# A change to a kernel

A Trainium2 kernel in raw Bass for eight cores. Each change is traced through the code before it is run; then its result is given, and at the end why.

## The inputs

From the reference program:

~~~python
D_MODEL = 1024
BATCH = 1
SEQ = 1024
DEPTH = 1
HY_WIDTH = 768
HY_ORDER = 2
HY_SHORT_CONV = 3
HY_EMB_DIM = 33
HY_FILTER_HIDDEN = 64
HY_FAST_DECAY = 0.3
HY_SLOW_DECAY = 1.5
HY_DECAY_TARGET = 1e-2
HY_MOD_SHIFT = 0.0
HEAD_DIM = 64
HEADS_PER_GROUP = 8
DILATED_GROUPS = ((128, 1), (512, 4), (2048, 16))
N_GROUPS = 3
AT_HEADS = N_GROUPS * HEADS_PER_GROUP
AT_QKV = AT_HEADS * HEAD_DIM
AT_WIDTH = HEADS_PER_GROUP * HEAD_DIM
BAND_BLOCK = 64
NORM_EPS = 1e-6
NEG_INF = -1e30
IN_COLS = 3 * HY_WIDTH + HY_WIDTH + 3 * AT_QKV + AT_WIDTH + 2 * D_MODEL
kernel_name = 'hybrid_hyena_dilated_attn_encoder_block'
_drawn_inputs = setup_inputs
def setup_inputs(seed: int = 0) -> dict:
    key = jax.random.key(seed)
    ks = jax.random.split(key, 20)
    f32 = jnp.float32
    def nrm(k, shape, scale):
        return jax.random.normal(k, shape, f32) * scale
    return {
        'x': nrm(ks[0], (BATCH, SEQ, D_MODEL), 1.0),
        'norm_g': 1.0 + nrm(ks[1], (DEPTH, D_MODEL), 0.05),
        'w_in': nrm(ks[2], (DEPTH, D_MODEL, IN_COLS), D_MODEL ** -0.5),
        'b_in': nrm(ks[3], (DEPTH, IN_COLS), 0.02),
        'conv_w': nrm(ks[4], (DEPTH, HY_SHORT_CONV, 3 * HY_WIDTH), HY_SHORT_CONV ** -0.5),
        'conv_b': nrm(ks[5], (DEPTH, 3 * HY_WIDTH), 0.02),
        'hf_w1': nrm(ks[6], (DEPTH, HY_EMB_DIM, HY_FILTER_HIDDEN), HY_EMB_DIM ** -0.5),
        'hf_b1': nrm(ks[7], (DEPTH, HY_FILTER_HIDDEN), 0.02),
        'hf_w2': nrm(ks[8], (DEPTH, HY_FILTER_HIDDEN, HY_FILTER_HIDDEN), HY_FILTER_HIDDEN ** -0.5),
        'hf_b2': nrm(ks[9], (DEPTH, HY_FILTER_HIDDEN), 0.02),
        'hf_w3': nrm(ks[10], (DEPTH, HY_FILTER_HIDDEN, HY_FILTER_HIDDEN), HY_FILTER_HIDDEN ** -0.5),
        'hf_b3': nrm(ks[11], (DEPTH, HY_FILTER_HIDDEN), 0.02),
        'hf_w4': nrm(ks[12], (DEPTH, HY_FILTER_HIDDEN, HY_ORDER * 2 * HY_WIDTH), 0.02),
        'hf_freq': 1.0 + nrm(ks[13], (DEPTH, HY_FILTER_HIDDEN), 0.05),
        'hy_skip': nrm(ks[14], (DEPTH, HY_ORDER, HY_WIDTH), 0.1),
        'q_norm_g': 1.0 + nrm(ks[15], (DEPTH, HEAD_DIM), 0.05),
        'k_norm_g': 1.0 + nrm(ks[16], (DEPTH, HEAD_DIM), 0.05),
        'w_hy_out': nrm(ks[17], (DEPTH, HY_WIDTH, D_MODEL), HY_WIDTH ** -0.5),
        'w_at_out': nrm(ks[18], (DEPTH, AT_WIDTH, D_MODEL), AT_WIDTH ** -0.5),
        'w_out': nrm(ks[19], (DEPTH, D_MODEL, D_MODEL), D_MODEL ** -0.5),
    }
def setup_inputs(seed=0):
    import zlib
    import numpy as np
    out = dict(_drawn_inputs(seed))
    spreads = {}
    factors = {'hf_b1': 4.566,
     'hf_b2': 4.061,
     'hf_b3': 3.887,
     'q_norm_g': 8.0,
     'k_norm_g': 8.0,
     'hf_freq': 2.681}
    for name, (base, spread) in spreads.items():
        noise = np.random.default_rng([zlib.crc32(name.encode()), seed]).standard_normal(out[name].shape)
        drawn = base * np.exp(spread * noise) if base else spread * noise
        out[name] = jnp.asarray(drawn.astype(out[name].dtype))
    for name, factor in factors.items():
        out[name] = (out[name] * factor).astype(out[name].dtype)
    return out
~~~

## The kernel

This version passes the check below. Parts that the changes do not touch are left out, as marked.

~~~python
from contextlib import ExitStack
import concourse.bass as bass
from concourse import mybir
F32 = mybir.dt.float32
F32R = mybir.dt.float32r
ACT = mybir.ActivationFunctionType
ALU = mybir.AluOpType
CORES = 8
P = 128
D = 1024
S = 1024
KT = D // P
HY = 768
HYT = HY // P
HD = 64
# ... lines 16 to 18 left out
PAIRS = 4
# ... lines 20 to 24 left out
NB_IN = 80
EPS = 1e-6
OWN_STEP = 4
# ... lines 28 to 31 left out
LEFT, RIGHT, OWN, CLASS = 0, 128, 256, 256
# ... lines 33 to 37 left out
NJ, NM = 8, 16
CH = 128
CHUNKS = HY // CH
class Arena:
    def __init__(self, nc, start, end):
        self.nc, self.at, self.end = nc, start, end
    def take(self, name, shape, dt=F32):
        n = 4
        for d in shape[1:]:
            n *= d
        t = self.nc.alloc_sbuf_tensor_at(name, shape, dt, offset=self.at)
        self.at += (n + 31) // 32 * 32
        assert self.at <= self.end, (name, self.at, self.end)
        return t
def sems(ctx, nc, *names):
    return [ctx.enter_context(nc.semaphore(n)) for n in names]
class Panels:
    ELEMS = 2048
    def __init__(self, ctx, nc, name, arena, sources, raw, more=None):
        self.sources = sources
        self.raw = [arena.take(f"{name}_raw{b}", [P, self.ELEMS]) for b in range(raw)]
        if more:
# ... lines 60 to 74 stand in the diff
            eng.wait_ge(self.low_done, u - self.n_raw + 1)
        src = self.sources[u]
        eng.dma_start(self.raw[b][:].rearrange("p (k n) -> p k n", k=src.shape[1]), src).then_inc(self.loaded[b], 16)
    def high(self, act, u, free=None):
# ... lines 79 to 91 stand in the diff
    def __init__(self, ctx, nc, io, at_raw, at_split):
        self.sources = [columns(io[name], 0, D, k, k + 2) for name, k1 in (("w_at_out", PAIRS), ("w_hy_out", HYT), ("w_out", KT)) for k in range(0, k1, 2)]
        size = 4 * Panels.ELEMS
        self.raw = [Arena(nc, at, at + size).take(f"wout_raw{b}", [P, Panels.ELEMS]) for b, at in enumerate(at_raw)]
        self.split = [Arena(nc, at, at + 2 * size).take(f"wout_split{b}", [P, 2, Panels.ELEMS], F32R) for b, at in enumerate(at_split)]
        self.loaded = sems(ctx, nc, "wout_loaded0", "wout_loaded1")
        self.high_done, self.low_done, self.used = sems(ctx, nc, "wout_high", "wout_low", "wout_used")
    def load(self, eng, u):
        if u >= 2:
            eng.wait_ge(self.low_done, u - 1)
        eng.dma_start(self.raw[u % 2][:].rearrange("p (k n) -> p k n", k=2), self.sources[u]).then_inc(self.loaded[u % 2], 16)
    def high(self, act, u):
        act.wait_ge(self.loaded[u % 2], 16 * (u // 2 + 1))
        if self.SLOT[u] in self.SLOT[:u]:
            act.wait_ge(self.used, u - self.SLOT[:u][::-1].index(self.SLOT[u]))
        act.activation(self.split[self.SLOT[u]][:, 0, :], self.raw[u % 2][:], ACT.Copy).then_inc(self.high_done, 1)
    def low(self, dve, u):
        dve.wait_ge(self.high_done, u + 1)
        split = self.split[self.SLOT[u]]
        dve.tensor_tensor(split[:, 1, :], self.raw[u % 2][:], split[:, 0, :].bitcast(F32), ALU.subtract).then_inc(self.low_done, 1)
    def part(self, u, which):
        return self.split[self.SLOT[u]][:, which, :].rearrange("p (k n) -> p k n", k=2)
def columns(w, first, width, k0=0, k1=None):
    return w.rearrange("(k p) n -> p k n", p=P)[:, k0:k1, first:first + width]
def token_sources(a, b):
    return [(a, t * P) if t * P < NAT_A else (b, t * P - NAT_A) for t in range(KT)]
def normalise(nc, ps, keep, arena, over, io):
    xa, xb = keep["xa"], keep["xb"]
    sq, cols_in, cols_p, eps, panels = keep["sq"], keep["cols_in"], keep["cols_p"], keep["eps"], keep["panels"]
# ... lines 121 to 126 left out
    with ExitStack() as ctx:
        x_in = sems(ctx, nc, *[f"x_in{t}" for t in range(KT)])
        gain_in, table_in, scale_in, rows_clear, rows_ready, cols_full, cols_kept, gains_ready = sems(
            ctx, nc, "gain_in", "table_in", "scale_in", "rows_clear", "rows_ready", "cols_full", "cols_kept", "gains_ready")
        eps_ready, squared, root_done, rstd_done, scaled, turned, x_high, x_low = sems(
            ctx, nc, "eps_ready", "squared", "root_done", "rstd_done", "x_scaled", "x_turned", "x_high", "x_low")
        bank = lambda t: ps[:, 2 * (t % 3):2 * (t % 3) + 2, :].rearrange("p a (k n) -> p (a k) n", n=P)
        with nc.Block() as block:
            @block.sync
            def _(sync):
                sync.dma_start(xt[:, 0, :], io["x_nat"][0:P, :]).then_inc(x_in[0], 16)
                sync.dma_start(gain[:], io["norm_g"][0].partition_broadcast(P)).then_inc(gain_in, 16)
# ... lines 139 to 143 left out
            def _(pool):
                pool.memset(eps[:], EPS).then_inc(eps_ready, 1)
                pool.dma_start(sq[:], io["squares"]).then_inc(table_in, 16)
                pool.memset(rows_in[:], 0.0).then_inc(rows_clear, 1)
                pool.memset(rows_p[:], 0.0).then_inc(rows_clear, 1)
                pool.dma_start(keep["q_gain"][:], io["q_scale"]).then_inc(scale_in, 16)
                pool.wait_ge(rows_clear, 2)
                pool.dma_start(rows_in[0:NB_IN, :], io["b_in"].rearrange("a (c p) -> (a c) p", p=P)).then_inc(rows_ready, 16)
# ... lines 152 to 159 left out
            def _(act):
                def square(t):
                    act.wait_ge(x_in[t], 16)
                    if t:
                        act.wait_ge(squared, t)
                    act.activation(ps[:, 6:8, :].rearrange("p a n -> p (a n)"), xt[:, t, :], ACT.Square,
                                   accum_out=stat[:, 0, t:t + 1]).then_inc(squared, 1)
                def root(t):
                    act.wait_ge(squared, t + 1)
                    act.activation(stat[:, 1, t:t + 1], stat[:, 0, t:t + 1], ACT.Sqrt, bias=eps[:], scale=1.0 / D).then_inc(root_done, 1)
                def high(t):
                    dst, col = tiles[t]
                    act.wait_ge(turned, t + 1)
                    act.activation(dst[0][:, :, col:col + P], bank(t), ACT.Copy).then_inc(x_high, 1)
# ... lines 174 to 186 left out
            def _(dve):
# ... lines 188 to 190 left out
                def scale(t):
                    dve.wait_ge(rstd_done, t + 1)
                    dve.scalar_tensor_tensor(xt[:, t, :], xt[:, t, :], stat[:, 2, t:t + 1], gain[:], ALU.mult, ALU.mult).then_inc(scaled, 1)
                def low(t):
                    dst, col = tiles[t]
# ... lines 196 to 214 left out
                dve.tensor_scalar(keep["q_gain"][:], keep["q_gain"][:], cols_p[:, ROW_QG:ROW_QG + 1], None, ALU.mult).then_inc(gains_ready, 1)
            @block.tensor
            def _(pe):
                ident = sq[:, 0, :]
                pe.wait_ge(table_in, 16)
                for t in range(KT):
# ... lines 221 to 225 left out
                    last.then_inc(turned, 1)
# ... lines 227 to 229 left out
                pe.transpose(ps[:, 6, P:2 * P], rows_p[:], ident).then_inc(cols_full, 1)
# ... lines 231 to 236 left out
def hyena_in(nc, ps, keep, arena, later, io, v_tok, x1_tok):
    xa, xb, xe, panels = keep["xa"], keep["xb"], keep["xe"], keep["panels"]
    ident, cols_in, cols_p, h_t, x2g = keep["sq"][:, 0, :], keep["cols_in"], keep["cols_p"], keep["h_t"], keep["x2g"]
# ... lines 240 to 249 left out
    eps = keep["eps"]
    FULL = 2 * HYT
    SIDES = 3 * HYT
    with ExitStack() as ctx:
        tok_out = sems(ctx, nc, "tok_out0", "tok_out1")
        proj_done, bank_free, z_clear, z_ready, conv_step, conv_done, turned, tok_ready = sems(
            ctx, nc, "proj_done", "bank_free", "z_clear", "z_ready", "conv_step", "conv_done", "turned", "tok_ready")
        xe_in0, xe_in1, gain_in, xe_by_act, xe_by_dve, xe_turned = sems(
            ctx, nc, "xe_in0", "xe_in1", "gain_ext_in", "xe_by_act", "xe_by_dve", "xe_turned")
        xe_in = (xe_in0, xe_in1)
        mask_in, mlp_clear, mlp_in, mlp_prod, mlp_step, mlp_done = sems(
            ctx, nc, "mask_in", "mlp_clear", "mlp_in", "mlp_prod", "mlp_step", "mlp_done")
        with nc.Block() as block:
            @block.sync
            def _(sync):
# ... lines 265 to 269 left out
                for h in range(2):
                    sync.dma_start(gain[h][:], io["norm_g"][0][512 * h:512 * h + 512].partition_broadcast(P)).then_inc(gain_in, 16)
# ... lines 272 to 277 left out
            def _(pool):
# ... lines 279 to 283 left out
                for e in range(2):
                    pool.dma_start(h_t[64 * e:64 * e + 33, :], io["z_t"][:, e * S:(e + 1) * S]).then_inc(mlp_in, 16)
                    for n, name in enumerate(("hf_w1", "hf_w2", "hf_w3")):
                        w = io[name]
                        pool.dma_start(hw[64 * e:64 * e + w.shape[0], n, 64 * e:64 * e + HD], w).then_inc(mlp_in, 16)
                for n in range(FULL):
                    pool.wait_ge(tok_ready, n + 1)
                    dst = (v_tok, x1_tok)[n // HYT]
                    i = n % HYT
                    pool.dma_start(dst[i], tok[:, n % 2].rearrange("p j c -> p (j c)")).then_inc(tok_out[n % 2], 16)
# ... lines 294 to 296 left out
            def _(pe):
# ... lines 298 to 318 left out
                def turn(n):
# ... lines 320 to 322 left out
                    if n in MLP_AT:
                        pe.wait_ge(mlp_step, 7 * MLP_AT.index(n) + 1)
                    if n in EXT_AT:
                        pe.wait_ge(xe_by_dve, 4 * EXT_AT.index(n) + 4)
                    rows = zc[:, n % 2, :].rearrange("p (s j) -> p j s", j=NJ)
                    for j in range(NJ):
                        last = pe.transpose(ps[:, 4 + 2 * (n % 2) + j // 4, (j % 4) * P:(j % 4 + 1) * P], rows[:, j], ident)
                    last.then_inc(turned, 1)
# ... lines 331 to 356 left out
            def _(act):
                def evacuate(n):
                    act.wait_ge(proj_done, n + 1)
                    bias = cols_in[:, n:n + 1]
# ... lines 361 to 366 left out
                    act.activation(z[:, n % 2, 1:w + 1], src[:, 0:w], ACT.Identity, bias=bias).then_inc(z_ready, 1)
                    act.wait_ge(z_ready, n + 1)
                    act.sem_inc(bank_free, 1)
                def keep_tokens(n):
                    act.wait_ge(turned, n + 1)
                    if n >= 2:
                        act.wait_ge(tok_out[n % 2], 16 * (n // 2))
                    act.activation(tok[:, n % 2].rearrange("p j n -> p (j n)"),
                                   ps[:, 4 + 2 * (n % 2):6 + 2 * (n % 2), :].rearrange("p a n -> p (a n)"), ACT.Copy).then_inc(tok_ready, 1)
                def square_tile(i):
# ... lines 377 to 384 left out
                    act.activation(stat[:, 1, i:i + 1], stat[:, 0, i:i + 1], ACT.Sqrt, bias=eps[:], scale=1.0 / D).then_inc(xe_by_act, 1)
                def high_tile(i):
                    at = EXT_AT[i]
                    act.wait_ge(xe_turned, i + 1)
                    act.activation(xe[0][:, :, i * P:(i + 1) * P], ps[:, 4 + 2 * (at % 2):6 + 2 * (at % 2), :].rearrange("p a (k n) -> p (a k) n", n=P),
                                   ACT.Copy).then_inc(xe_by_act, 1)
# ... lines 391 to 406 left out
            def _(dve):
                def taps(n, out, sources, count):
                    tap = [cols_p[:, n + 18 * j:n + 18 * j + 1] for j in range(3)]
                    shift = cols_p[:, ROW_CONV_B + n:ROW_CONV_B + n + 1]
                    dve.tensor_scalar(out, sources[0], tap[0], shift, ALU.mult, ALU.add).then_inc(conv_step, 1)
                    dve.wait_ge(conv_step, count + 1)
                    dve.scalar_tensor_tensor(out, sources[1], tap[1], out, ALU.mult, ALU.add).then_inc(conv_step, 1)
                    dve.wait_ge(conv_step, count + 2)
                    dve.scalar_tensor_tensor(out, sources[2], tap[2], out, ALU.mult, ALU.add).then_inc(conv_done, 1)
                def convolve(n):
                    dve.wait_ge(z_ready, n + 1)
                    if n < FULL:
                        if n >= 2:
                            dve.wait_ge(turned, n - 1)
                        taps(n, zc[:, n % 2, :], [z[:, n % 2, j:j + S] for j in range(3)], 2 * n)
                    else:
# ... lines 423 to 425 left out
                        before = z[:, n % 2, 1 + LEFT:1 + LEFT + 1]
                        dve.tensor_tensor(before, before, mask[:], ALU.mult).then_inc(conv_step, 1)
# ... lines 428 to 445 left out
                def scale_tile(i):
# ... lines 447 to 450 left out
                    for h in range(2):
                        x = xt[:, i % 2, 512 * h:512 * h + 512]
                        dve.scalar_tensor_tensor(x, x, stat[:, 2, i:i + 1], gain[h][:], ALU.mult, ALU.mult).then_inc(xe_by_dve, 1)
                def low_tile(i):
                    at = EXT_AT[i]
                    dve.wait_ge(xe_by_act, 3 * i + 3)
                    dve.tensor_tensor(xe[1][:, :, i * P:(i + 1) * P], ps[:, 4 + 2 * (at % 2):6 + 2 * (at % 2), :].rearrange("p a (k n) -> p (a k) n", n=P),
                                      xe[0][:, :, i * P:(i + 1) * P].bitcast(F32), ALU.subtract).then_inc(xe_by_dve, 1)
                for n in range(SIDES):
                    if n % 2 == 0:
                        panels.low(dve, n // 2 + 1)
                    convolve(n)
                    if n + 1 in EXT_AT:
                        scale_tile(EXT_AT.index(n + 1))
                    if n in MLP_AT:
                        mlp_layer(MLP_AT.index(n))
                    if n in EXT_AT:
                        low_tile(EXT_AT.index(n))
def first_column(kind, g):
    return COL_QKV + ("q", "k", "v").index(kind) * 1536 + g * 512
VALUE_TILES = [(0, "a", P * t, P) for t in range(4)] + [(0, "a", 512, 64), (1, "e", CLASS, P), (1, "e", CLASS + P, 64),
# ... lines 472 to 483 stand in the diff
    return (COL_GATE_AT + 512 * n if kind == "gate" else first_column(kind, n)), 512
def in_panels(w):
    out = [columns(w, first, 256) for first in range(0, 3 * HY, 256)]
    for job, part in PANELS:
        first, width = job_columns(*ROW_JOBS[job])
        out.append(columns(w, first, width) if width == 256 else columns(w, first, width, 4 * part, 4 * part + 4))
    return out
def own_inputs(nc, ps, keep, arena, later, io, mix):
# ... lines 492 to 501 stand in the diff
        first_row.append(len(rows))
        if kind in "kv":
            rows += [(job, where, col, width, t) for t, (g, where, col, width) in enumerate(VALUE_TILES) if g == n]
        else:
            rows.append((job, "e", OWN, P, None))
    first_row.append(len(rows))
    kind_of = lambda i: ROW_JOBS[rows[i][0]][0]
# ... lines 509 to 546 stand in the diff
                return row_full, first_row[job + 1]
            return half_used, sum(part == 0 and ROW_JOBS[job][0] != "hy" for job, part in PANELS[:before + 1])
        with nc.Block() as block:
            @block.sync
            def _(sync):
                for u in range(U0 + panels.n_raw, UNTIL):
                    panels.load(sync, u)
                mix.load_early(sync, panels)
            @block.gpsimd
# ... lines 556 to 564 stand in the diff
                    job, part = PANELS[u - U0]
                    tiles, width = (KT, 256) if kind_of(i) == "hy" else (4, 512)
                    ends = kind_of(i) == "hy" or part == 1
                    if i == first_row[job]:
                        pe.wait_ge(panels.low_done, u + 1)
                    if part == 0 and i >= BANKS:
                        pe.wait_ge(row_kept, i - BANKS + 1)
                    _, where, col, n, _ = rows[i]
                    x = xa if where == "a" else xe
                    for k in range(tiles):
                        for wp, xp in SPLIT:
                            last = pe.matmul(ps[0:n, i % BANKS, 0:width], x[xp][:, 4 * part + k, col:col + n], panels.part(u, wp)[:, k, :],
                                             start=(part == 0 and k == 0 and wp == xp), stop=(ends and k == tiles - 1 and wp == 1))
                    if ends:
                        last.then_inc(row_full, 1)
                    elif i + 1 == first_row[job + 1]:
                        last.then_inc(half_used, 1)
                def turn(r):
                    n = rows[turned_rows[r]][3]
                    i = turned_rows[r]
                    if kind_of(i) == "hy":
                        pe.wait_ge(hy_done, ROW_JOBS[rows[i][0]][1] + 1)
                    else:
                        pe.wait_ge(normed, norm_rows.index(i) + 1)
                    if r >= 2:
                        if kind_of(turned_rows[r - 2]) == "k":
                            pe.wait_ge(k_kept, keys_until(r - 1))
# ... lines 592 to 598 stand in the diff
            @block.scalar
# ... lines 600 to 606 stand in the diff
                        act.wait_ge(row_kept, i + 1)
                        act.activation(g, g, ACT.Silu if n == 0 else ACT.Sigmoid).then_inc(gate_done, 1)
                    elif kind == "hy":
# ... lines 610 to 657 stand in the diff
                    dve.tensor_tensor(by_head, by_head, norm[0:w, r % RING, 2, :].unsqueeze(2).to_broadcast([w, HEADS, HD]), ALU.mult).then_inc(normed, 1)
                def turn(r):
# ... lines 660 to 672 stand in the diff
    return slice(4 * (j % 2) + j // 2, P, NJ)
class MixInputs:
    def __init__(self, ctx, nc, low, early, io, v_tok, x1_tok):
        self.io, self.v_tok, self.x1_tok = io, v_tok, x1_tok
        at_start = low.at
        self.filt = low.take("filter_mid", [P, NM, 2, CH])
        self.stage_f = low.take("stage_filter", [P, NJ, 2, 2, CH])
        self.spectra = low.take("spectra", [P, 3, 4, 2, 2 * CH])
        at_scores = low.at - 8 * N_KEYS
        at_spectra = low.at - 4 * 3 * 4 * 2 * 2 * CH
        at_folded = low.at
        self.folded = low.take("filter_folded", [P, 4, 2, 2, CH])
        self.dec = low.take("decay_chunk", [P, 4, 4, CH])
        at_tapped = low.at
        self.tapped = low.take("filter_taps", [P, 2, 2, 2, 2, CH])
        at_w4 = low.at
        self.w4 = low.take("w4_all", [P, 2, HY])
# ... lines 690 to 708 left out
        slot = 8 * Panels.ELEMS
# ... lines 710 to 717 left out
        self.dft_in, self.w4_in, self.zero_in, self.v_in, self.x1_in, self.dist_in = sems(ctx, nc, "dft_in", "w4_in", "zero_in", "v_in", "x1_in", "dist_in")
        self.dec_in = sems(ctx, nc, *[f"dec_in{n}" for n in range(4)])
# ... lines 720 to 725 left out
    def load_early(self, eng, panels):
        last = len(panels.sources)
        eng.wait_ge(panels.low_done, last - 2)
        eng.dma_start(self.w4z[0:HD], self.io["w4_zero"]).then_inc(self.zero_in, 16)
        eng.dma_start(self.w4z[HD:HD + 1], self.io["hy_skip"].rearrange("a o c -> a (o c)")).then_inc(self.zero_in, 16)
# ... lines 731 to 733 left out
        for d in range(2):
            eng.dma_start(self.w4[64 * d:64 * d + HD], self.io["hf_w4"].rearrange("k (o d c) -> k d o c", o=2, d=2)[:, d]).then_inc(self.w4_in, 16)
# ... lines 736 to 915 left out
def step_counts():
    order, nth, seen = {}, {}, {}
    def count(*step):
# ... lines 919 to 925 left out
WHOLE = [t for t in range(NV) if VALUE_TILES[t][3] == P]
SHORT = [t for t in range(NV) if VALUE_TILES[t][3] < P]
def attend_and_mix(ctx_all, nc, ps, keep, high, mix, io, out_rows, stored):
    k_t, q_t, val, at_gate, ident, stat = keep["k_t"], keep["q_t"], keep["val"], keep["at_gate"], keep["sq"][:, 0, :], keep["stat"]
# ... lines 930 to 946 left out
    panels = OutPanels(ctx_all, nc, io, (mix.at_raw, at_stage), mix.at_split + [at_mid_t, mix.at_late])
# ... lines 948 to 956 left out
    slots = lambda n: slice(2 * (n % 2), 2 * (n % 2) + 2)
# ... lines 958 to 963 left out
    with ExitStack() as ctx:
        zero_full, zero_ready, taps_full, row_cleared, taps_ready, folded_ready, f_full, f_kept, k_full, k_kept = sems(
# ... lines 966 to 998 left out
        with nc.Block() as block:
            @block.sync
            def _(sync):
# ... lines 1002 to 1005 left out
                def gate():
# ... lines 1007 to 1054 left out
                do = dict(gate=gate, taps=taps, second=second, first=first, inverse=inverse, filter=filter, spectrum=spectrum, load=load, store=store)
# ... lines 1056 to 1058 left out
            def _(pool):
# ... lines 1060 to 1074 left out
                do = dict(taps=taps, first=first, inverse=inverse, filter=filter)
                all_steps(lambda name, *a: do[name](*a) if name in do else None)
            @block.tensor
            def _(pe):
                def score(e):
                    rows, pair = slice(64 * (e % 2), 64 * (e % 2) + 64), e // 2
# ... lines 1081 to 1088 left out
                def turn(e):
# ... lines 1090 to 1092 left out
                    for at, t in enumerate(WHOLE + SHORT):
                        n = VALUE_TILES[t][3]
                        bank, slot = (4 + at // 4, at % 4) if n == P else (6, at - len(WHOLE))
# ... lines 1096 to 1250 left out
                def own(c):
# ... lines 1252 to 1275 left out
                def up(u, *half_of):
                    job = (panels.AT, panels.HY, panels.OUT)[int(u >= panels.HY[0]) + int(u >= panels.OUT[0])]
# ... lines 1278 to 1310 left out
                do = dict(up=up, turn_merged=turn_merged, score=score, turn=turn, weigh=weigh, out=out, zero=zero_taps, taps=taps, filter=filter, spectrum=spectrum, first=first,
# ... lines 1312 to 1314 left out
            def _(act):
# ... lines 1316 to 1319 left out
                def turn(e):
# ... lines 1321 to 1346 left out
                def first(c, o, n):
# ... lines 1348 to 1352 left out
                    act.activation(stages[o][:, 4 * n:4 * n + 4].rearrange("p j h c -> p h j c"),
                                   ps[:, first_bank(c, o, n):first_bank(c, o, n) + 2, :].rearrange("p h (j c) -> p h j c", j=4), ACT.Copy).then_inc(d_kept, 1)
                def inverse(c, s):
# ... lines 1356 to 1360 left out
                    act.activation(mid_t[:, 8 * s:8 * s + 8].rearrange("p (m h) c -> p h m c", h=2),
                                   ps[:, 6:8, :].rearrange("p h (m c) -> p h m c", m=4), ACT.Copy).then_inc(i_kept, 1)
                def own(c):
# ... lines 1364 to 1366 left out
                    act.activation(own_rows[:].rearrange("p (h a) n -> p h (a n)", h=2), ps[:, 6:8, 0:2 * CH], ACT.Copy).then_inc(own_kept, 1)
                def own_last(c):
                    act.wait_ge(y_ready, c + 1)
                    act.activation(y_high[:, c, :], y_own[:], ACT.Copy).then_inc(y_high_done, 1)
                def high(u):
# ... lines 1372 to 1383 left out
                def turn_merged(h):
                    act.wait_ge(m_turned, h + 1)
                    act.activation(m_high[:, 4 * h:4 * h + 4, :].rearrange("p k n -> p (k n)"), ps[:, 6 + h, :], ACT.Copy).then_inc(m_high_done, 1)
                do = dict(high=high, turn_merged=turn_merged, score=score, turn=turn, out=out, filter=filter, spectrum=spectrum, first=first, inverse=inverse, own=own, own_last=own_last)
                all_steps(lambda name, *a: do[name](*a) if name in do else None)
            @block.vector
            def _(dve):
                def score(e):
# ... lines 1392 to 1399 left out
                    dve.tensor_scalar(stat[:, 1, e:e + 1], stat[:, 0, e:e + 1], -HEAD_SLOPE ** (e + 1), None, ALU.mult).then_inc(neg_ready, 1)
                def turn(e):
# ... lines 1402 to 1405 left out
                def gate():
# ... lines 1407 to 1410 left out
                    dve.tensor_tensor(og[:].rearrange("p (e d) -> p e d", d=HD), ps[:, 7, :].rearrange("p (e d) -> p e d", d=HD),
                                      stat[:, 3, :].unsqueeze(2).to_broadcast([P, HEADS, HD]), ALU.mult).then_inc(o_ready, 1)
                    dve.wait_ge(o_ready, 1)
                    dve.tensor_tensor(og[:], og[:], at_gate[:], ALU.mult).then_inc(o_ready, 1)
# ... lines 1415 to 1418 left out
                def zero_taps(o):
# ... lines 1420 to 1422 left out
                    for i in range(ZERO_PARTS):
                        cols = slice(2 * CH * i, 2 * CH * (i + 1))
                        dve.tensor_tensor(zero[32 * i:32 * i + 1, o], ps[0:1, 0:2, :].rearrange("p a n -> p (a n)")[:, cols],
                                          w4z[HD:HD + 1, HY * o + 2 * CH * i:HY * o + 2 * CH * (i + 1)], ALU.add).then_inc(zero_ready, 1)
# ... lines 1427 to 1444 left out
                def second(c, o, g):
# ... lines 1446 to 1448 left out
                    if g == 0:
                        dve.wait_ge(k_kept, 8 * c + 8)
# ... lines 1451 to 1453 left out
                    dve.tensor_tensor(prod.rearrange("p (x k) n -> p x k n", x=2),
                                      ps[:, 4 + g % 2, :].rearrange("p (x n) -> p x n", x=2).unsqueeze(2).to_broadcast([P, 2, 2, 2 * CH]),
                                      spec.unsqueeze(1).to_broadcast([P, 2, 2, 2 * CH]), ALU.mult).then_inc(prod_done, 1)
                    dve.wait_ge(prod_done, at)
                    if o == 0:
                        dve.wait_ge(own_full, latest(("second", c, o, g), "own"))
# ... lines 1460 to 1462 left out
                    dve.tensor_tensor(ybuf[:, g, 1], prod[:, 1], prod[:, 2], ALU.add).then_inc(y_done, 1)
# ... lines 1464 to 1466 left out
                def last_product(c, n):
# ... lines 1468 to 1474 left out
                    dve.tensor_tensor(pairs(u), ps[:, bank:bank + 2, 0:2 * CH].rearrange("p b (a c) -> p b a c", a=2), pairs(x1),
                                      ALU.mult).then_inc(r_used, 1)
                def own_last(c):
# ... lines 1478 to 1480 left out
                    dve.tensor_tensor(y_own[:], ps[:, 5, 0:P], x2g[:, c, :], ALU.mult).then_inc(y_ready, 1)
# ... lines 1482 to 1485 left out
                def gate_at():
                    dve.wait_ge(panels.used, len(panels.AT))
                    dve.wait_ge(x_full, nth["second", CHUNKS - 1, 0, 3])
                    dve.tensor_tensor(merged[:], ps[:, 0:2, :].rearrange("p a n -> p (a n)"), gates[:, D:2 * D], ALU.mult).then_inc(at_gated, 1)
                def merge(h):
# ... lines 1491 to 1495 left out
                    dve.tensor_tensor(branch[:, cols], ps[:, 2 + h, :], gates[:, cols], ALU.mult).then_inc(branch_ready, 1)
                    dve.wait_ge(branch_ready, h + 1)
                    dve.tensor_tensor(merged[:, cols], merged[:, cols], branch[:, cols], ALU.add).then_inc(merged_ready, 1)
# ... lines 1499 to 1506 left out
                def store():
                    for h in range(2):
                        cols = slice(512 * h, 512 * h + 512)
                        dve.wait_ge(sum_full, h + 1)
                        dve.tensor_tensor(x_own[:, cols], ps[:, h, :], x_own[:, cols], ALU.add).then_inc(o_added, 1)
                do = dict(low=low, gate_at=gate_at, merge=merge, turn_merged=turn_merged, store=store, score=score, turn=turn, gate=gate, out=out, zero=zero_taps, taps=taps, second=second, last=last_product, own_last=own_last)
                all_steps(lambda name, *a: do[name](*a) if name in do else None)
def program(nc, io, out):
    v_tok = nc.dram_tensor("v_tok_d", (CHUNKS, P, NJ * CH), F32).ap()
    x1_tok = nc.dram_tensor("x1_tok_d", (CHUNKS, P, NJ * CH), F32).ap()
    end = nc.sbuf_usable_end
    end_in = (end - 4 * Panels.ELEMS) // 64 * 64
    with ExitStack() as ctx:
        [stored] = sems(ctx, nc, "stored")
        ps = ctx.enter_context(nc.psum_tensor("psum", [P, 8, 512], F32))
        base = (nc.sbuf_base + 63) // 64 * 64
        kept = Arena(nc, base, end)
        keep = {"sq": kept.take("squares_sb", [P, 2, P]), "cols_in": kept.take("cols_in", [P, NB_IN]),
                "cols_p": kept.take("cols_p", [P, ROWS_P]), "eps": kept.take("eps_sb", [P, 1]),
                "q_gain": kept.take("q_gain", [P, PAIRS]), "stat": kept.take("softmax_stat", [P, 4, HEADS]),
                "x2g": kept.take("x2_gated", [P, HYT, P]), "h_t": kept.take("h_t", [P, S])}
        written_later = kept.at
        keep |= {"o_parts": [kept.take(f"o_{n}", [P, PAIRS, P], F32R) for n in ("high", "low")],
                "y_parts": [kept.take(f"y_{n}", [P, HYT, P], F32R) for n in ("high", "low")]}
        main = Arena(nc, kept.at, end)
        start = main.at
        keep["xa"] = [main.take(f"xa_{n}", [P, KT, NAT_A], F32R) for n in ("high", "low")]
        at_ext = main.at
        keep["xe"] = [main.take(f"xe_{n}", [P, KT, EXT], F32R) for n in ("high", "low")]
        keep["panels"] = Panels(ctx, nc, "win", main, in_panels(io["w_in"]), 2, Arena(nc, end_in, end))
        after = main.at
        keep["xb"] = [main.take(f"xb_{n}", [P, KT, NAT_B], F32R) for n in ("high", "low")]
        normalise(nc, ps, keep, Arena(nc, main.at, end_in), Arena(nc, at_ext, after), io)
        hyena_in(nc, ps, keep, Arena(nc, main.at, end_in), Arena(nc, written_later, start), io, v_tok, x1_tok)
        own = Arena(nc, after, end_in)
        keep["mix"] = own.take("mixing_gates", [P, 2 * D])
# ... lines 1543 to 1551 stand in the diff
        attend_and_mix(ctx, nc, ps, keep, Arena(nc, after_gates, end), mix, io, out, stored)
def transform_tables():
    import math
    import numpy as np
    f32 = np.float32
    bq = np.arange(8)
    tau = 2.0 * np.pi
    a = np.arange(16)
    def times(j):
        return (64 * a[None, :] + 8 * bq[:, None] + j).reshape(-1)
    def inverse(k1, c, n):
        angle = tau * k1 * n / 2048.0
        sign = np.where((n // 64) % 2, -1.0, 1.0)
        return np.where(k1 > 0, np.where(c == 0, 2 * np.cos(angle), -2 * np.sin(angle)), np.where(c == 0, 1.0, sign)) / 2048.0
    col_b, col_c, col_m = (x.reshape(-1) for x in np.meshgrid(bq, np.arange(2), np.arange(8), indexing="ij"))
    m1 = np.zeros((8, 2, 128, 128))
    i2 = np.zeros((8, 2, 128, 128))
    for j in range(8):
# ... lines 1570 to 1598 left out
    rows = (8 * (2 * bb + c) + 4 * (jj % 2) + jj // 2).argsort()
# ... lines 1600 to 1636 left out
    pair = np.kron(np.eye(2), np.ones((64, 64)))
# ... lines 1638 to 1650 left out
def kernel(**inputs):
# ... lines 1652 to 1666 left out
    for core in range(CORES):
        back, r = divmod(core, OWN_STEP)
        x = given["x"][0][::-1] if back else given["x"][0]
        own = OWN_STEP * np.arange(S // OWN_STEP) + r
        rows = np.concatenate([np.maximum(own[:128] - 1, 0), own[:128] + 1, own])
# ... lines 1672 to 1679 left out
    io = {k[3:]: nc.dram_tensor(k, a.shape, _mybir.dt.from_np(a.dtype), kind="ExternalInput").ap() for k, a in maps[0].items()}
# ... lines 1681 to 1684 left out
    for core in range(CORES):
        back, r = divmod(core, OWN_STEP)
        own = OWN_STEP * np.arange(P) + r
        y[0, S - 1 - own if back else own] = results[core]["out_rows"]
    return y
~~~

## The check

Each version is built for the chip and then run in the instruction-level simulator with its race detector on. The run must end, and the outputs must be finite and agree with the reference within bounds. A version can fail by a data race, a semaphore race, a deadlock, NaN or inf, wrong values, a read of memory that it has not written, or a refusal by the build. The simulator fills memory that was never written with NaN and refuses most reads of bytes that still belong to an earlier tile.

## Change 1, to the kernel above

~~~diff
--- before.py
+++ after.py
@@ -60,15 +60,13 @@
             self.raw.append(more.take(f"{name}_raw{raw}", [P, self.ELEMS]))
         self.n_raw = len(self.raw)
         self.split = [arena.take(f"{name}_split{b}", [P, 2, self.ELEMS], F32R) for b in range(2)]
-        self.name, self.wide_from = name, len(sources)
+        self.split = [(t[:, 0, :], t[:, 1, :]) for t in self.split]
+        self.name, self.slots = name, PANEL_SLOTS
         self.loaded = sems(ctx, nc, *[f"{name}_loaded{b}" for b in range(self.n_raw)])
         self.high_done, self.low_done = sems(ctx, nc, f"{name}_high", f"{name}_low")
-    def widen(self, arena, first, count):
-        assert first % 2 == 0
-        self.wide_from = first
-        self.split += [arena.take(f"{self.name}_split{2 + b}", [P, 2, self.ELEMS], F32R) for b in range(count)]
-    def slot(self, u):
-        return self.split[u % 2 if u < self.wide_from else (u - self.wide_from) % len(self.split)]
+    def add_split(self, high, low):
+        at = len(self.split)
+        self.split.append(tuple(a.take(f"{self.name}_split{at}_{part}", [P, self.ELEMS], F32R)[:] for part, a in (("high", high), ("low", low))))
     def load(self, eng, u):
         b = u % self.n_raw
         if u >= self.n_raw:
@@ -79,13 +77,13 @@
         act.wait_ge(self.loaded[u % self.n_raw], 16 * (u // self.n_raw + 1))
         if free:
             act.wait_ge(*free)
-        act.activation(self.slot(u)[:, 0, :], self.raw[u % self.n_raw][:], ACT.Copy).then_inc(self.high_done, 1)
+        act.activation(self.split[self.slots[u]][0], self.raw[u % self.n_raw][:], ACT.Copy).then_inc(self.high_done, 1)
     def low(self, dve, u):
         dve.wait_ge(self.high_done, u + 1)
-        dve.tensor_tensor(self.slot(u)[:, 1, :], self.raw[u % self.n_raw][:], self.slot(u)[:, 0, :].bitcast(F32),
+        dve.tensor_tensor(self.split[self.slots[u]][1], self.raw[u % self.n_raw][:], self.split[self.slots[u]][0].bitcast(F32),
                           ALU.subtract).then_inc(self.low_done, 1)
     def part(self, u, which):
-        return self.slot(u)[:, which, :].rearrange("p (k n) -> p k n", k=self.sources[u].shape[1])
+        return self.split[self.slots[u]][which].rearrange("p (k n) -> p k n", k=self.sources[u].shape[1])
 class OutPanels:
     SLOT = (2, 0, 1, 2, 0, 1, 2, 3, 4)
     AT, HY, OUT = range(0, 2), range(2, 5), range(5, 9)
@@ -472,12 +470,18 @@
                                                           (2, "e", CLASS, P), (2, "e", CLASS + P, P)]
 NV = len(VALUE_TILES)
 KEY_COLUMNS = [0, 128, 256, 384, 512, 576, 704, 768, 896]
-ROW_JOBS = ([("k", 0), ("k", 1), ("hy", 0), ("v", 0), ("k", 2), ("q", 0), ("v", 1), ("q", 1), ("v", 2), ("hy", 1), ("q", 2), ("hy", 2)] +
-            [("gate", n) for n in range(5)])
-NATURAL_JOBS = 4
+ROW_JOBS = [("k", 0), ("q", 0), ("v", 0), ("q", 1), ("hy", 0), ("k", 1), ("q", 2), ("hy", 1), ("k", 2), ("gate", 0), ("v", 1), ("gate", 1),
+            ("hy", 2), ("v", 2), ("gate", 2), ("gate", 3), ("gate", 4)]
+LAST_NATURAL = ROW_JOBS.index(("v", 0))
 BASE_PANELS = 3 * HYT // 2
 PANELS = [(job, part) for job, (kind, _) in enumerate(ROW_JOBS) for part in range(1 if kind == "hy" else 2)]
-WIDE_FROM = BASE_PANELS + next(i for i, (job, _) in enumerate(PANELS) if job == NATURAL_JOBS)
+def panel_slots():
+    first = BASE_PANELS % 2
+    natural = PANELS.index((LAST_NATURAL, 1)) + 1
+    own = [(first, 2, 1 - first)[n % 3] for n in range(natural)]
+    old = sorted((0, 1), key=lambda b: max(n for n in range(natural) if own[n] == b))
+    return [u % 2 for u in range(BASE_PANELS)] + own + [(*old, 3, 4, 5)[n % 5] for n in range(len(PANELS) - natural)]
+PANEL_SLOTS = panel_slots()
 def job_columns(kind, n):
     if kind == "hy":
         return COL_GATE_HY + 256 * n, 256
@@ -492,10 +496,10 @@
     xa, xe, panels, ident, cols_p, eps = keep["xa"], keep["xe"], keep["panels"], keep["sq"][:, 0, :], keep["cols_p"], keep["eps"]
     k_t, q_t, val, x2g = keep["k_t"], keep["q_t"], keep["val"], keep["x2g"]
     RING, LAG = 4, 3
-    bias = arena.take("row_bias", [P, 512])
+    bias = [arena.take("row_bias_a", [P, 512]), later.take("row_bias_b", [P, 512])]
     norm = arena.take("qk_norm", [P, RING, 3, HEADS])
     raw = later.take("qk_rows", [P, RING, 512])
-    squares = later.take("qk_squares", [P, 512])
+    squares = ps[:, 5, :]
     gate_of = lambda n: keep["mix"][:, 512 * (n - 1):512 * n] if n else keep["at_gate"][:]
     rows, first_row = [], []
     for job, (kind, n) in enumerate(ROW_JOBS):
@@ -509,38 +513,43 @@
     turned_rows = [i for i in range(len(rows)) if kind_of(i) in ("k", "q", "hy")]
     norm_rows = [i for i in turned_rows if kind_of(i) != "hy"]
     keys_until = lambda r: sum(kind_of(i) == "k" for i in turned_rows[:r])
-    BANKS = 6
-    U0, UNTIL, WIDE = BASE_PANELS, BASE_PANELS + len(PANELS), panels.wide_from
-    N_SPLIT = len(panels.split)
+    BANKS, TURN_BANK = 5, 6
+    U0, UNTIL = BASE_PANELS, BASE_PANELS + len(PANELS)
+    def used_before(at):
+        before = [n for n in range(at) if PANEL_SLOTS[U0 + n] == PANEL_SLOTS[U0 + at]]
+        return before[-1] if before else PANELS.index((LAST_NATURAL, 1)) if PANEL_SLOTS[U0 + at] >= 3 else None
     def all_jobs(step):
-        ahead, due, unit = U0, [], 0
+        ahead, due, unit, started = 1, [], 0, None
         for at, (job, part) in enumerate(PANELS):
-            u = U0 + at
-            until = min(u + (3 if u >= WIDE else 1), UNTIL - 1)
-            for split in range(ahead + 1, until + 1):
-                step("split", split)
-            ahead = max(ahead, until)
-            ends = at + 1 == len(PANELS) or PANELS[at + 1][0] != job
+            while ahead < min(at + 4, len(PANELS)) and (used_before(ahead) is None or used_before(ahead) < at):
+                step("split", U0 + ahead)
+                ahead += 1
+            ends = part == 1 or ROW_JOBS[job][0] == "hy"
             for i in range(first_row[job], first_row[job + 1]):
-                step("product", u, i)
+                step("product", U0 + at, i)
                 if ends:
-                    step("keep", i)
-                    if i in turned_rows:
-                        due.append((unit + LAG, turned_rows.index(i)))
+                    step("add", i)
+                if started is not None:
+                    step("scale", started)
+                    started = None
+                if ends and i in norm_rows:
+                    step("square", i)
+                    started = i
+                if ends and i in turned_rows:
+                    due.append((unit + LAG, turned_rows.index(i)))
                 while due and due[0][0] <= unit:
                     step("turn", due.pop(0)[1])
                 unit += 1
         for _, r in due:
             step("turn", r)
     with ExitStack() as ctx:
-        bias_in, half_used, row_full, row_kept, sq_ready, sum_ready, root_ready, recip, normed, turned, k_kept, turn_kept, hy_done, gate_done = sems(
-            ctx, nc, "row_bias_in", "half_used", "row_full", "row_kept", "qk_sq_ready", "qk_sum_ready", "qk_root_ready", "qk_recip", "qk_normed",
+        bias_in = sems(ctx, nc, "row_bias_in_a", "row_bias_in_b")
+        half_used, row_full, row_kept, sq_ready, sum_ready, root_ready, recip, normed, turned, k_kept, turn_kept, hy_done, gate_done = sems(
+            ctx, nc, "half_used", "row_full", "row_kept", "qk_sq_ready", "qk_sum_ready", "qk_root_ready", "qk_recip", "qk_normed",
             "qk_turned", "keys_kept", "turned_kept", "hy_gate_done", "gate_done")
         def free(u):
-            if WIDE + 2 <= u < WIDE + N_SPLIT:
-                return row_full, first_row[NATURAL_JOBS]
-            before = u - (N_SPLIT if u >= WIDE + 2 else 2) - U0
-            if before < 0:
+            before = used_before(u - U0)
+            if before is None:
                 return None
             job, part = PANELS[before]
             if part or ROW_JOBS[job][0] == "hy":
@@ -556,9 +565,9 @@
             def _(pool):
                 for job, (kind, n) in enumerate(ROW_JOBS):
                     first, width = job_columns(kind, n)
-                    if job:
-                        pool.wait_ge(row_kept, first_row[job])
-                    pool.dma_start(bias[:, 0:width], io["b_in"][0][first:first + width].partition_broadcast(P)).then_inc(bias_in, 16)
+                    if job > 1:
+                        pool.wait_ge(row_kept, first_row[job - 1])
+                    pool.dma_start(bias[job % 2][:, 0:width], io["b_in"][0][first:first + width].partition_broadcast(P)).then_inc(bias_in[job % 2], 16)
             @block.tensor
             def _(pe):
                 def product(u, i):
@@ -592,7 +601,7 @@
                         else:
                             pe.wait_ge(turn_kept, r - 1 - keys_until(r - 1))
                     for pair in range(2 if kind_of(i) == "hy" else PAIRS):
-                        last = pe.transpose(ps[:, BANKS + r % 2, pair * P:pair * P + n], raw[0:n, r % RING, pair * P:(pair + 1) * P], ident[0:n, 0:n])
+                        last = pe.transpose(ps[:, TURN_BANK + r % 2, pair * P:pair * P + n], raw[0:n, r % RING, pair * P:(pair + 1) * P], ident[0:n, 0:n])
                     last.then_inc(turned, 1)
                 do = dict(product=product, turn=turn)
                 all_jobs(lambda name, *a: do[name](*a) if name in do else None)
@@ -600,7 +609,7 @@
             def _(act):
                 def split(u):
                     panels.high(act, u, free(u))
-                def keep_row(i):
+                def add(i):
                     kind, n = ROW_JOBS[rows[i][0]]
                     if kind == "gate":
                         g = gate_of(n)
@@ -610,48 +619,50 @@
                         x = raw[:, turned_rows.index(i) % RING, 0:256]
                         act.wait_ge(row_kept, i + 1)
                         act.activation(x, x, ACT.Silu).then_inc(hy_done, 1)
-                    elif kind != "v":
-                        r, w, at = turned_rows.index(i), rows[i][3], norm_rows.index(i)
-                        act.wait_ge(row_kept, i + 1)
-                        if at:
-                            act.wait_ge(sum_ready, at)
-                        act.activation(squares[0:w, :], raw[0:w, r % RING, :], ACT.Square).then_inc(sq_ready, 1)
-                        act.wait_ge(sum_ready, at + 1)
-                        act.activation(norm[0:w, r % RING, 1, :], norm[0:w, r % RING, 0, :], ACT.Sqrt, bias=eps[0:w], scale=1.0 / HD).then_inc(root_ready, 1)
+                def square(i):
+                    r, w, at = turned_rows.index(i), rows[i][3], norm_rows.index(i)
+                    act.wait_ge(row_kept, i + 1)
+                    if at:
+                        act.wait_ge(sum_ready, at)
+                    act.activation(squares[0:w, :], raw[0:w, r % RING, :], ACT.Square).then_inc(sq_ready, 1)
+                    act.wait_ge(sum_ready, at + 1)
+                    act.activation(norm[0:w, r % RING, 1, :], norm[0:w, r % RING, 0, :], ACT.Sqrt, bias=eps[0:w], scale=1.0 / HD).then_inc(root_ready, 1)
                 def turn(r):
                     _, _, _, n, t = rows[turned_rows[r]]
                     if t is not None:
                         act.wait_ge(turned, r + 1)
-                        act.activation(k_t[:, :, KEY_COLUMNS[t]:KEY_COLUMNS[t] + n], ps[:, BANKS + r % 2, :].rearrange("p (a n) -> p a n", a=PAIRS)[:, :, 0:n],
+                        act.activation(k_t[:, :, KEY_COLUMNS[t]:KEY_COLUMNS[t] + n], ps[:, TURN_BANK + r % 2, :].rearrange("p (a n) -> p a n", a=PAIRS)[:, :, 0:n],
                                        ACT.Copy, scale=cols_p[:, ROW_KG:ROW_KG + 1]).then_inc(k_kept, 1)
-                do = dict(split=split, keep=keep_row, turn=turn)
+                do = dict(split=split, add=add, square=square, turn=turn)
                 all_jobs(lambda name, *a: do[name](*a) if name in do else None)
             @block.vector
             def _(dve):
                 def split(u):
                     panels.low(dve, u)
-                def keep_row(i):
+                def add(i):
                     job, _, _, w, t = rows[i]
                     kind, n = ROW_JOBS[job]
                     if i == first_row[job]:
-                        dve.wait_ge(bias_in, 16 * (job + 1))
+                        dve.wait_ge(bias_in[job % 2], 16 * (job // 2 + 1))
                     dve.wait_ge(row_full, i + 1)
                     if kind in ("v", "gate"):
                         dst = val[0:w, t, :] if kind == "v" else gate_of(n)
-                        dve.tensor_tensor(dst, ps[0:w, i % BANKS, :], bias[0:w, :], ALU.add).then_inc(row_kept, 1)
+                        dve.tensor_tensor(dst, ps[0:w, i % BANKS, :], bias[job % 2][0:w, :], ALU.add).then_inc(row_kept, 1)
                         return
                     r = turned_rows.index(i)
                     if r >= RING:
                         dve.wait_ge(turned, r - RING + 1)
                     if kind == "hy":
-                        dve.tensor_tensor(raw[:, r % RING, 0:256], ps[:, i % BANKS, 0:256], bias[:, 0:256], ALU.add).then_inc(row_kept, 1)
+                        dve.tensor_tensor(raw[:, r % RING, 0:256], ps[:, i % BANKS, 0:256], bias[job % 2][:, 0:256], ALU.add).then_inc(row_kept, 1)
                         return
-                    at = norm_rows.index(i)
-                    x = raw[0:w, r % RING, :]
-                    by_head = x.rearrange("p (e d) -> p e d", d=HD)
-                    dve.tensor_tensor(x, ps[0:w, i % BANKS, :], bias[0:w, :], ALU.add).then_inc(row_kept, 1)
+                    dve.tensor_tensor(raw[0:w, r % RING, :], ps[0:w, i % BANKS, :], bias[job % 2][0:w, :], ALU.add).then_inc(row_kept, 1)
+                def square(i):
+                    r, w, at = turned_rows.index(i), rows[i][3], norm_rows.index(i)
                     dve.wait_ge(sq_ready, at + 1)
                     dve.tensor_reduce(norm[0:w, r % RING, 0, :], squares[0:w, :].rearrange("p (e d) -> p e d", d=HD), mybir.AxisListType.X, ALU.add).then_inc(sum_ready, 1)
+                def scale(i):
+                    r, w, at = turned_rows.index(i), rows[i][3], norm_rows.index(i)
+                    by_head = raw[0:w, r % RING, :].rearrange("p (e d) -> p e d", d=HD)
                     dve.wait_ge(root_ready, at + 1)
                     dve.reciprocal(norm[0:w, r % RING, 2, :], norm[0:w, r % RING, 1, :]).then_inc(recip, 1)
                     dve.wait_ge(recip, at + 1)
@@ -660,13 +671,13 @@
                     kind, g = ROW_JOBS[rows[turned_rows[r]][0]]
                     if kind == "q":
                         dve.wait_ge(turned, r + 1)
-                        dve.tensor_tensor(q_t[:, :, g, :], ps[:, BANKS + r % 2, :].rearrange("p (a n) -> p a n", a=PAIRS),
+                        dve.tensor_tensor(q_t[:, :, g, :], ps[:, TURN_BANK + r % 2, :].rearrange("p (a n) -> p a n", a=PAIRS),
                                           keep["q_gain"][:].unsqueeze(2).to_broadcast([P, PAIRS, P]), ALU.mult).then_inc(turn_kept, 1)
                     elif kind == "hy":
                         dve.wait_ge(turned, r + 1)
                         x = x2g[:, 2 * g:2 * g + 2, :]
-                        dve.tensor_tensor(x, x, ps[:, BANKS + r % 2, 0:2 * P].rearrange("p (a n) -> p a n", a=2), ALU.mult).then_inc(turn_kept, 1)
-                do = dict(split=split, keep=keep_row, turn=turn)
+                        dve.tensor_tensor(x, x, ps[:, TURN_BANK + r % 2, 0:2 * P].rearrange("p (a n) -> p a n", a=2), ALU.mult).then_inc(turn_kept, 1)
+                do = dict(split=split, add=add, square=square, scale=scale, turn=turn)
                 all_jobs(lambda name, *a: do[name](*a) if name in do else None)
 EVEN, ODD = (0, 2, 4, 6), (1, 3, 5, 7)
 def class_rows(j):
@@ -1543,9 +1554,13 @@
         after_gates = own.at
         keep["k_t"] = own.take("keys_t", [P, PAIRS, N_KEYS])
         keep["q_t"] = own.take("queries_t", [P, PAIRS, GROUPS, P])
+        at_values = own.at + 4 * 512 * 5
         keep["val"] = own.take("values", [P, NV, 512])
         keep["at_gate"] = own.take("attention_gate", [P, 512])
-        keep["panels"].widen(Arena(nc, start, after), WIDE_FROM, 3)
+        keep["panels"].add_split(Arena(nc, after, after_gates), Arena(nc, at_values, at_values + 4 * 512 * 4))
+        natural = Arena(nc, start, at_ext)
+        for _ in range(3):
+            keep["panels"].add_split(natural, natural)
         raw_at = after - 4 * Panels.ELEMS * (2 + 2 * 2)
         mix = MixInputs(ctx, nc, Arena(nc, start, after), (raw_at, raw_at + 4 * Panels.ELEMS, end_in), io, v_tok, x1_tok)
         own_inputs(nc, ps, keep, own, Arena(nc, written_later, kept.at), io, mix)
~~~

### Trace

1. The diff, hunk by hunk.
 - `Panels`: `split` becomes a list of (high, low) access patterns. `widen` and `slot` go; `add_split` and the table `PANEL_SLOTS` replace them.
 - `ROW_JOBS` is reordered, and `LAST_NATURAL` and `panel_slots()` are new.
 - `own_inputs` buffers: `bias` becomes two tiles, one taken from `later`; `squares` moves to PSUM bank 5; `BANKS` goes from 6 to 5; turns use `TURN_BANK` 6 and 7.
 - `all_jobs`: new split look-ahead. `keep` is divided into `add`, `square` and a delayed `scale`. `free` uses `used_before`.
 - `bias_in` becomes two semaphores, and the Pool prefetches one job further.
 - `program`: split 2 lies over `mixing_gates` and values 5 to 8; splits 3 to 5 lie in `start`..`at_ext`.

2. Space.
 - `later` spans `o_parts` (2·4·128·4 = 4096 bytes) plus `y_parts` (2·6·128·4 = 6144), which is 10240. It now holds `row_bias_b` 2048 + `qk_rows` 8192 = 10240, an exact fit; formerly it held 8192 + 2048.
 - Split 2 high is 8192 bytes in `Arena(nc, after, after_gates)`. `mixing_gates` is 2·1024·4 = 8192, so it fits.
 - Split 2 low is 8192 bytes in 4·512·4 = 8192, starting at value tile 5. `VALUE_TILES` has five group-0 tiles, two of group 1 and two of group 2, so tiles 5 to 8 exist.
 - Splits 3 to 5 need 3·16384 = 49152 bytes, and `natural` ends at `at_ext`. `NAT_A` is left out. The old version put three 16384-byte slots at `start` while later jobs still read `xe` at `at_ext`. Had they crossed `at_ext`, the old values would have been spoiled. Hence `at_ext - start` is at least 49152, which means `NAT_A` of at least 768, and the assertion holds.

3. The slot table. `BASE_PANELS` = 9, so `first` = 1. Jobs k0, q0, v0 give panels n = 0..5, and `natural` = 6.
 - Own slots are 1,2,0,1,2,0. The last uses are slot 1 at n=3 and slot 0 at n=5, so `old` = (1, 0).
 - Then n=6→1, 7→0, 8→3, 9→4, 10→5, 11→1, and so on to n=30→5 (31 panels).
 - Panel u=9 is split in `hyena_in` into slot 1, which equals the old `9 % 2`. `ahead = 1` matches that earlier split.

4. Does each split wait for the slot's last reader?
 - n=1 (slot 2) and n=2 (slot 0) get None. Their earlier occupants belong to the preceding block, and n=2 had no wait before the change either.
 - n=3 follows n=0: `half_used` 1. n=4 follows n=1: `row_full` 5. n=5 follows n=2: `half_used` 2.
 - n=6 follows n=3: `row_full` 6. n=7 follows n=5: `row_full` 11.
 - n=8, 9, 10 have no predecessor and slot ≥ 3, so `used_before` gives 5, also `row_full` 11.
 - Is `xa` dead then? Jobs k0 and v0 are the only ones reading "a"; q and hy rows carry "e", and group 1 and 2 tiles carry "e". The last `xa` read is therefore n=5, so no split lands under a live activation.

5. Does split 2 meet the data it overlies? Its last reader is n=4. Values 5 and 6 are written by job 10, values 7 and 8 by job 13, and gates 1 to 4 from job 11 on. Each DVE add waits `row_full` of a much later row, and the skill's TensorE page says matmuls complete in program order. Values 0 to 4, `k_t`, `q_t` and `at_gate` lie elsewhere.

6. Look-ahead, run by hand.
 - at=0: splits 1 and 2; 3 stops because 0<0 is false.
 - at=1: split 3. at=2: 4. at=3: 5. at=4: 6 (3<4). at=5: none.
 - at=6: 7, 8, 9 (5<6). at=7: 10. at=8: 11 (before 6<8).
 - Every panel is split before its product, in rising order, so `low_done >= u + 1` keeps its meaning.
 - Of the products, a split waits only on those of an earlier `at`.

7. PSUM banks. The largest job has five rows. k0 opens banks 0..4 for part 0, and part 1 adds to the same ones. Row 5 waits `row_kept` 1. v0 rows 6..10 take 1,2,3,4,0, and row 10 waits `row_kept` 6, which is q0's add. No job needs a bank held by itself. Products use 0..4, squares 5, turns 6 and 7.

8. Bank 5 has two users. ACT writes with `act.activation(squares[0:w, :], ...)`; DVE reads after `sq_ready`. The next ACT write waits `sum_ready` at its index, so reading and writing never overlap. A 4-byte ACT write to PSUM and a DVE reduce with its one tensor input there are legal by the skill's PSUM page. Rows 0:w are written before rows 0:w are read.

9. The delayed scale. Could a turn come too early?
 - k0 row 0 ends at unit 5, its scale is at unit 6 and its turn at unit 8.
 - Row 4 adds at unit 9 and needs `turned` 1, from the turn at unit 8.
 - In general add r needs turn r-4, due at most at unit_r - 1.
 - The one variable `started` is consumed before it is set again, since `scale` precedes `square`. The last norm row is in job 8, so none is left over.

10. Deadlock. DVE may do `add(i)` before `scale(i-1)`, and splits also precede a pending scale. The product that `add(i)` awaits is preceded on PE only by turns at least three units old, whose scales were already issued. ACT finishes `square(i-1)` using only DVE's `square(i-1)`, before any split. All engines follow one step sequence and each wait on a step names an earlier step or an earlier part of the same step, so no cycle forms.

11. Ring reuse of `norm` and `raw`. DVE's add of row r waits `turned` r-3, and that turn waited on `normed` or `hy_done`. ACT's Sqrt waits `sum_ready` of its own row, raised by a DVE instruction behind the old reciprocal and multiply. Part 2 of `norm` is rewritten only after those waits too.

12. Bias. Job j>1 waits `row_kept` `first_row[j-1]`, so every add of job j-2 is complete before its tile is overwritten. DVE awaits 16·(job//2+1) on the parity's semaphore. Job j+2's DMA starts only after job j's wait was met, so increments of two DMAs never mix. `row_bias_b` is written at once over the previous block's `later` arena; the closing lines of that block's Pool section (294–296) are left out.

13. Remaining places. There are still 40 panels, so `load_early`'s `last - 2` still names panel 37 with raw buffers modulo 3. The other destinations (690–717) are left out. Counters for k, q and hy rise in group order, as the turns expect. New tensor names are distinct, and removed names have no printed reader left.

14. Weighing. No printed line yields a fault. The riskiest new access is splits 3 to 5 over `xa`, closed by the `PANELS.index((LAST_NATURAL, 1))` fallback, which makes them await `row_full` 11. What remains is unseen: `NAT_A`, the end of the previous block's Pool section and the early destinations. The forecast is that this version passes.

Verdict before the run: it passes the check (chance of passing: 87 in 100).

### Result

The version passed the check. It also gave the right result on a Trainium2 chip.

## Why change 1 passed

A near version failed with a semaphore race:

~~~text
SemaphoreRace: DVE (I-3242) waits for semaphore $162 row_bias_in >= 16, which can be met by Pool (I-2183) (incremented it to 16) and also by Pool (I-2184) (incremented it to 32): on hardware the wait may pass after either.
~~~

From that version to this one:

~~~diff
--- before.py
+++ after.py
@@ -544,6 +544,7 @@
             step("turn", r)
     with ExitStack() as ctx:
-        bias_in, half_used, row_full, row_kept, sq_ready, sum_ready, root_ready, recip, normed, turned, k_kept, turn_kept, hy_done, gate_done = sems(
-            ctx, nc, "row_bias_in", "half_used", "row_full", "row_kept", "qk_sq_ready", "qk_sum_ready", "qk_root_ready", "qk_recip", "qk_normed",
+        bias_in = sems(ctx, nc, "row_bias_in_a", "row_bias_in_b")
+        half_used, row_full, row_kept, sq_ready, sum_ready, root_ready, recip, normed, turned, k_kept, turn_kept, hy_done, gate_done = sems(
+            ctx, nc, "half_used", "row_full", "row_kept", "qk_sq_ready", "qk_sum_ready", "qk_root_ready", "qk_recip", "qk_normed",
             "qk_turned", "keys_kept", "turned_kept", "hy_gate_done", "gate_done")
         def free(u):
@@ -567,5 +568,5 @@
                     if job > 1:
                         pool.wait_ge(row_kept, first_row[job - 1])
-                    pool.dma_start(bias[job % 2][:, 0:width], io["b_in"][0][first:first + width].partition_broadcast(P)).then_inc(bias_in, 16)
+                    pool.dma_start(bias[job % 2][:, 0:width], io["b_in"][0][first:first + width].partition_broadcast(P)).then_inc(bias_in[job % 2], 16)
             @block.tensor
             def _(pe):
@@ -643,5 +644,5 @@
                     kind, n = ROW_JOBS[job]
                     if i == first_row[job]:
-                        dve.wait_ge(bias_in, 16 * (job + 1))
+                        dve.wait_ge(bias_in[job % 2], 16 * (job // 2 + 1))
                     dve.wait_ge(row_full, i + 1)
                     if kind in ("v", "gate"):
~~~

The place where the near version broke is the bias prefetch. With `if job > 1:`, Pool issues the bias DMAs of jobs 0 and 1 with no wait between them, so both can be in flight. The near version already had two tiles but one counter: `.then_inc(bias_in, 16)` for each, and `dve.wait_ge(bias_in, 16 * (job + 1))`. Its message has DVE waiting for `row_bias_in >= 16`, which either Pool I-2183 (to 16) or I-2184 (to 32) can meet. Each bias DMA adds 16 and Pool issues them in job order, so these are the DMAs of jobs 0 and 1.

The rule is in the message and in the skill's DMA page: two DMAs in flight on one semaphore can fill a count before the first has landed, so each in-flight slot that is waited for alone needs its own semaphore. Job 0's add could then read `row_bias_a` before it is loaded. The near version on a chip: not run.

Here `bias_in[job % 2]` with `16 * (job // 2 + 1)` gives each tile its own counter. Within one parity, job j+2's DMA waits `row_kept` at `first_row[j + 1]`, reached only after job j's adds, which follow job j's bias wait. So at most one DMA per semaphore is in flight, and the same wait protects the tile's reuse.

The trace in hindsight. The forecast was right. Step 12 decided it: parity semaphores, and job j+2's DMA issued only after job j's wait.

Step 4 is false in "n=2 had no wait before the change either". Formerly u = 11 gave before = 11 - 2 - 9 = 0, so it waited `half_used` 1; n=1 had none. The conclusion stands, as slot 0's earlier occupant is panel 8 of the preceding block.

Step 10 is false in "using only DVE's square(i-1)": ACT's square also waits `row_kept`, from DVE's add. That add comes earlier, so no cycle follows. The same step's "All engines follow one step sequence" holds only for PE, ACT and DVE: sync and gpsimd run loops of their own, whose waits in this block name earlier splits and adds, so the conclusion stands.

Steps 2, 12 and 13 touched left-out lines (`NAT_A`, the end of the previous block's Pool section, early-load destinations); the pass in simulator and on the chip shows no fault there in these runs.

To carry over. When a change lets a second DMA start before the first one's wait is met, check that each in-flight buffer that is waited for alone has its own semaphore and that reuse of that semaphore is held until its earlier wait has passed or the increments which that wait counts have landed.
